# Two-layer block: differential attention, state-space and Fourier mixing, feed-forward

A Trainium2 kernel in Tile, and a series of changes to it. Each change is traced through the code, then its result is given.

For each of two layers the kernel normalises and projects 1280 tokens, runs Fourier and state-space mixers as filler beside the projection, then attention, an output projection and a feed-forward stage. Tensor engine products run largely on high and low float32r halves of an fp32 value; vector, scalar and gpsimd do the elementwise work, and Q, K and mixer results pass through DRAM tiles. Pools give each tag a fixed number of slots: in attention PSUM is two two-bank `s` tiles and four one-bank `b` tiles. Generators such as `glu` and `mod_pe` are advanced by `self.step(fill)` between pieces of the main work and drained before the scope closes. Dependencies are tracked per tile, so waits come from reads, writes and slot reuse in the order of the code.

## The inputs

The reference program's inputs, by name, type and shape:

~~~text
x: float32 [1, 1024, 1024]
c: float32 [1, 1024]
ctx: float32 [1, 256, 1024]
c_ctx: float32 [1024]
w_mod: float32 [2, 1024, 6144]
b_mod: float32 [2, 6144]
g_norm1: float32 [2, 1024]
w_in: float32 [2, 1024, 2048]
g_qnorm: float32 [2, 64]
g_knorm: float32 [2, 64]
lam_q1: float32 [2, 64]
lam_k1: float32 [2, 64]
lam_q2: float32 [2, 64]
lam_k2: float32 [2, 64]
g_subln: float32 [2, 128]
ssm_a_re: float32 [2, 2, 16, 64]
ssm_a_im: float32 [2, 2, 16, 64]
ssm_log_dt: float32 [2, 2, 16]
ssm_b_re: float32 [2, 2, 16, 64, 16]
ssm_b_im: float32 [2, 2, 16, 64, 16]
ssm_c_re: float32 [2, 2, 16, 16, 64]
ssm_c_im: float32 [2, 2, 16, 16, 64]
ssm_d: float32 [2, 256]
w_glu: float32 [2, 256, 256]
b_glu: float32 [2, 256]
w_fnet: float32 [2, 4, 64, 64]
w_out: float32 [2, 1024, 1024]
g_norm2: float32 [2, 1024]
w_ff1: float32 [2, 1024, 4096]
w_ff2: float32 [2, 4096, 1024]
~~~

## The kernel

This version passes the check below. Parts that the changes do not touch are left out, as marked.

~~~python
import math
from itertools import chain
from contextlib import ExitStack, contextmanager, nullcontext
import numpy as np
import concourse.bacc as bacc
import concourse.bass as bass
import concourse.tile as tile
from concourse import mybir
from concourse.bass_utils import run_bass_kernel_spmd
from concourse.masks import make_identity
F32 = mybir.dt.float32
F32R = mybir.dt.float32r
BF16 = mybir.dt.bfloat16
I32 = mybir.dt.int32
AF = mybir.ActivationFunctionType
ALU = mybir.AluOpType
AX = mybir.AxisListType
DEPTH = 2
D = 1024
SEQ = 1024
CTX = 256
TOK = SEQ + CTX
NH = 4
DH = 64
SG = 16
SN = 64
SP = 16
NCH = TOK // 8
FF = 4096
EPS = 1e-6
KD = D // 128
GROUPS = ((0, 512), (512, 512), (1024, 256))
_INS = ('x', 'c', 'ctx', 'c_ctx', 'w_mod', 'b_mod', 'g_norm1', 'w_in', 'g_qnorm', 'g_knorm',
# ... lines 34 to 58 left out
class Block:
    def __init__(self, ctx, tc, io, out):
        self.tc, self.nc, self.io, self.out = tc, tc.nc, io, out
        self.pools = {}
        self.n = 0
        self.smtag = 'sm'
        ctx.enter_context(self.scope(cst=1, psm=1, s5=16, kv=4, w4=8, r2=3, t2=4))
        self.pools['pd'] = ctx.enter_context(tc.tile_pool(name='pd', bufs=1, space=bass.MemoryType.DRAM))
    @contextmanager
    def scope(self, psum=None, **bufs):
        old = dict(self.pools)
        with ExitStack() as ctx:
            for n, b in bufs.items():
                self.pools[n] = ctx.enter_context(self.tc.tile_pool(name=self.nm(n + '_'), bufs=b, reuse_waits='tile'))
            for n, b in (psum or {}).items():
                self.pools[n] = ctx.enter_context(self.tc.tile_pool(
                    name=self.nm(n + '_'), bufs=b, space=bass.MemoryType.PSUM, reuse_waits='tile'))
            yield
        self.pools = old
    def dense(self, f, **bufs):
        return self.scope(psum={'b': 8 - f, 'f': f}, **bufs)
    def nm(self, s):
        self.n += 1
        return f'{s}{self.n}'
    def tl(self, pool, shape, dt=F32):
        return self.pools[pool].tile(list(shape), dt, tag=pool, name=self.nm(pool + '_t'))
    def s5(self, shape, dt=F32):
        return self.tl('s5', shape, dt)
    def w4(self, shape, dt=F32):
        return self.tl('w4', shape, dt)
    def r2(self, shape=(128, 512), dt=F32):
        return self.tl('r2', shape, dt)
    def t2(self, shape=(128, 512), dt=F32):
        return self.tl('t2', shape, dt)
    def bg(self, shape, dt=F32):
        return self.tl('bg', shape, dt)
    def pb(self, shape=(128, 512)):
        return self.tl('b', shape)
    def pf(self, shape=(128, 512)):
        return self.tl('f' if 'f' in self.pools else 'b', shape)
    def psmall(self, shape, tag, bufs, dt=F32):
        return self.pools['psm'].tile(list(shape), dt, tag=tag, name=self.nm(tag), bufs=bufs)
    def sm(self, cols, dt=F32):
        return self.psmall([128, 32], self.smtag, 5, dt)[:, 0:cols]
    def c1(self, shape, name, dt=F32):
        return self.pools['cst'].tile(list(shape), dt, tag=name, name=self.nm(name))
    def dram(self, shape, name):
        return self.pools['pd'].tile(list(shape), F32, tag=name, name=name)
    def rsqrt(self, x, y, n):
        self.nc.gpsimd.tensor_tensor(y, x, self.mhalf[:, 0:n], ALU.pow)
# ... lines 109 to 122 left out
    def cmul(self, eng, o, a, b, t):
        eng.tensor_tensor(t[0], a[0], b[0], ALU.mult)
        eng.tensor_tensor(t[1], a[1], b[1], ALU.mult)
        eng.tensor_tensor(t[2], a[0], b[1], ALU.mult)
        eng.tensor_tensor(t[3], a[1], b[0], ALU.mult)
        eng.tensor_tensor(o[0], t[0], t[1], ALU.subtract)
        eng.tensor_tensor(o[1], t[2], t[3], ALU.add)
    def split(self, raw, h, l, eng=None):
        self.nc.scalar.copy(h, raw)
        (eng or self.nc.vector).tensor_tensor(l, raw, h, ALU.subtract)
    def load_raw(self):
# ... lines 134 to 167 left out
        return raw, rows, bm, scr, ab
    def setup(self, rows, bm):
        nc, io = self.nc, self.io
        self.idn = self.c1([128, 128], 'idn')
# ... lines 172 to 208 left out
    def lambdas(self):
        nc, io = self.nc, self.io
        lam = self.bg((128, 4, 2, 64))
        for j, n in enumerate(('lam_q1', 'lam_k1', 'lam_q2', 'lam_k2')):
            nc.sync.dma_start(lam[:, j].rearrange('p l d -> p (l d)'),
                              io[n].rearrange('(o l) d -> o (l d)', o=1).to_broadcast([128, 128]))
        pr = self.bg((128, 2, 2, 64))
        for j in range(2):
            nc.vector.tensor_tensor(pr[:, j], lam[:, 2 * j], lam[:, 2 * j + 1], ALU.mult)
        s = self.sm(4)
        nc.vector.reduce_sum(s.rearrange('p (j l) -> p j l', j=2), pr, axis=AX.X)
        e = self.sm(4)
        self.exp_exact(e, s, 4)
        self.nlam = self.c1([128, 2], 'nlam')
# ... lines 223 to 227 left out
    def xtiles(self):
        t = [self.tl('kv', [128, 2, TOK]) for _ in range(4)]
        return [t[k // 2][:, k % 2] for k in range(KD)]
    def load_x(self, raws):
        nc, io = self.nc, self.io
        X = self.xtiles()
        ssq = self.c1([128, 10], 'ssq0')
        rb = []
        for g, (s, w) in enumerate(GROUPS):
            nt = w // 128
            raw = raws[g * 4:g * 4 + nt]
            for t, r in enumerate(raw):
                jk = self.tl('qk', [128, D], BF16)
                nc.scalar.activation(jk, r, AF.Square, accum_out=ssq[:, g * 4 + t:g * 4 + t + 1])
            for k in range(KD):
                p = self.pb()
                for t in range(nt):
                    nc.tensor.transpose(p[:, t * 128:(t + 1) * 128], raw[t][:, k * 128:(k + 1) * 128], self.idn)
                if k % 2:
                    nc.vector.tensor_copy(X[k][:, s:s + w], p[:, :w])
                else:
                    nc.scalar.copy(X[k][:, s:s + w], p[:, :w])
        ms, rs = self.sm(10), self.sm(10)
        nc.vector.tensor_scalar(ms, ssq, 1.0 / D, EPS, ALU.mult, ALU.add)
        self.rsqrt(ms, rs, 10)
        for g, (s, w) in enumerate(GROUPS):
            rb.append(self.norm_rb(rs[:, g * 4:], w))
        return X, rb
    def mod_apply(self, l, j0, nb, pv):
        nc = self.nc
        mod = self.mod[l][:, j0:j0 + nb, :]
        bs = self.bmod[:, l, j0:j0 + nb].unsqueeze(2).to_broadcast([128, nb, 2])
        nc.vector.tensor_tensor(mod, pv[:, :, 0:2], bs, ALU.add)
        if pv.shape[2] == 4:
            nc.vector.tensor_tensor(mod, pv[:, :, 2:4], mod, ALU.add)
        for m, gn in ((1, self.gn1), (4, self.gn2)):
            lo, hi = max(j0, m * 8), min(j0 + nb, m * 8 + 8)
            if lo < hi:
                nc.vector.scalar_tensor_tensor(self.am[l][m // 4][:, lo - m * 8:hi - m * 8], self.mod[l][:, lo:hi, :], 1.0,
                                               gn[:, l, lo - m * 8:hi - m * 8].unsqueeze(2).to_broadcast([128, hi - lo, 2]),
                                               ALU.add, ALU.mult)
    def mod_first(self, l):
# ... lines 270 to 278 left out
        self.cw = self.c1([128, KD, 32], 'cw')
        nc.gpsimd.memset(self.cw, 0.0)
        nc.vector.tensor_copy(self.cw[:, :, 0:2], ca)
        for b in range(2):
            ps = [self.pf((4, 512)) for _ in range(2)]
            for k in range(KD):
# ... lines 285 to 294 left out
                for j in range(2):
                    for e in range(2):
                        nc.tensor.matmul(ps[j], cs[:, k], w[e][:, j * 512:j * 512 + 512],
                                         start=(k == 0 and e == 0), stop=(k == KD - 1 and e == 1))
            pt = self.pb((128, 8, 4))
            for j in range(2):
                o = self.tl('qk', (4, 512))
# ... lines 302 to 305 left out
        return W0
    def mod_rest(self, l, blocks, wt, at, dve, n=512, gate=False):
        nc, io = self.nc, self.io
        nb = n // 128
# ... lines 310 to 326 left out
        for b in blocks:
# ... lines 328 to 331 left out
            for k in range(KD):
# ... lines 333 to 335 left out
                for v in range(2):
# ... lines 337 to 342 left out
                    else:
                        pr = (w if v else wt([128, n])[:, 0:n]) if k else acc[v]
                        nc.gpsimd.tensor_tensor(pr, w, c.to_broadcast([128, n]), ALU.mult)
                        if k:
                            nc.gpsimd.tensor_tensor(acc[v], acc[v], pr, ALU.add)
                if k % 2 == 1:
                    yield
                if prev is not None and k == 3:
                    reduce(*prev)
                    prev = None
# ... lines 353 to 355 left out
        yield
    def mod_pe(self, l, blocks):
        nc, io = self.nc, self.io
        bursts = [(b, hf) for b in blocks for hf in range(2)]
        def load(i):
            b, hf = bursts[i]
            ws = []
            for q in range(4):
                w = self.tl('t2' if i % 2 else ('r2', 'r2', 'r2', 'mw')[q], [128, 512])
                nc.sync.dma_start(w, io['w_mod'][l, (hf * 4 + q) * 128:(hf * 4 + q + 1) * 128, b * 512:b * 512 + 512])
                ws.append(w)
            return ws
        nxt = load(0)
        yield
        for i, (b, hf) in enumerate(bursts):
            ws = nxt
            if i + 1 < len(bursts):
                nxt = load(i + 1)
            if hf == 0:
                p = self.pb()
            for q in range(4):
                nc.tensor.matmul(p[q * 32:q * 32 + 32], self.cw[:, hf * 4 + q], ws[q], start=(hf == 0), stop=(hf == 1),
                                 skip_group_check=True)
            yield
            if hf:
                o = self.bg((128, 512))
                nc.scalar.copy(o, p)
                pt = self.pb((128, 4, 4, 32))
                for j in range(4):
                    nc.tensor.transpose(pt[:, j].rearrange('p q v -> p (q v)'), o[:, j * 128:j * 128 + 128], self.idn)
                r = self.sm(8).rearrange('p (j v) -> p j v', v=2)
                nc.vector.reduce_sum(r, pt[:, :, :, 0:2].rearrange('p j q v -> p j v q'), axis=AX.X)
                self.mod_apply(l, b * 4, 4, r)
                yield
    def norm_rb(self, rs, w):
        nc = self.nc
        dg = self.t2()
        for t in range(w // 128):
            nc.vector.tensor_scalar(dg[:, t * 128:(t + 1) * 128], self.idn, rs[:, t:t + 1], None, ALU.mult)
        rb = self.pb()
        nc.tensor.matmul(rb[:, :w], self.ones, dg[:, :w], start=True, stop=True)
        return rb
    def norm_stats(self, X, s, w):
        nc = self.nc
        nt = w // 128
        acc = []
        for k in range(KD):
            q = self.tl('acc' if k == 1 else 't2', (128, 512))
            nc.scalar.activation(q[:, :w], X[k][:, s:s + w], AF.Square)
            if k < 2:
                acc.append(q)
            else:
                a, eng = (acc[1], nc.gpsimd) if k in (3, 5) else (acc[0], nc.vector)
                eng.tensor_tensor(a[:, :w], a[:, :w], q[:, :w], ALU.add)
                if k == KD - 1:
                    nc.vector.tensor_tensor(acc[0][:, :w], acc[0][:, :w], acc[1][:, :w], ALU.add)
            yield
        ps = self.pb((128, nt))
        for t in range(nt):
            nc.tensor.matmul(ps[:, t:t + 1], acc[0][:, t * 128:(t + 1) * 128], self.ones[:, 0:1],
                             start=(t == 0), stop=(t == nt - 1), skip_group_check=True)
        ms, rs = self.sm(nt), self.sm(nt)
        nc.vector.tensor_scalar(ms, ps, 1.0 / D, EPS, ALU.mult, ALU.add)
        self.rsqrt(ms, rs, nt)
        yield
        yield self.norm_rb(rs, w)
    def norm(self, X, H, L, s, w, A, B):
        for rb in self.norm_stats(X, s, w):
            yield
        self.norm_apply(X, H, L, s, w, rb[:, :w], A, B)
        yield
    def norm_apply(self, X, H, L, s, w, rb, A, B, shared=True):
        nc = self.nc
        v = 0 if s < SEQ else 1
        for k in range(KD):
            t = self.t2()
            nc.vector.scalar_tensor_tensor(t[:, :w], X[k][:, s:s + w], A[:, k, v:v + 1], rb, ALU.mult, ALU.mult)
            nc.scalar.activation(H[k][:, s:s + w], t[:, :w], AF.Identity, bias=B[:, k, v:v + 1])
            if shared and k in (1, 4):
                nc.scalar.activation(t[:, :w], t[:, :w], AF.Identity, bias=B[:, k, v:v + 1])
                nc.gpsimd.tensor_tensor(L[k][:, s:s + w], t[:, :w], H[k][:, s:s + w], ALU.subtract)
            else:
                nc.vector.scalar_tensor_tensor(L[k][:, s:s + w], t[:, :w], B[:, k, v:v + 1], H[k][:, s:s + w],
                                               ALU.add, ALU.subtract)
    def norm1(self, X, rb, between):
        with self.tc.high_priority():
            W0 = self.mod_first(0)
            H, L = self.pairs()
            chunks = ((0, 256), (256, 256), (512, 512), (1024, 256))
            for s, w in chunks[:1]:
                self.norm_apply(X, H, L, s, w, rb[0][:, s:s + w], self.am[0][0], self.mod[0][:, 0:8, :], False)
        for s, w in chunks[1:]:
            o = s % 512
            self.norm_apply(X, H, L, s, w, rb[s // 512][:, o:o + w], self.am[0][0], self.mod[0][:, 0:8, :], False)
            if s == 256:
                for _ in between:
                    pass
        return H, L, W0
    def pairs(self):
        t = [self.s5([128, TOK], F32R) for _ in range(2 * KD)]
        return t[0:4] + t[8:12], t[4:8] + t[12:16]
    def spill(self, X):
        for k in range(KD):
            self.nc.sync.dma_start(self.XD[k], X[k])
    def rope_tables(self, l):
# ... lines 461 to 464 left out
        self.gq, self.rope = [], []
        for j, n in enumerate(('g_qnorm', 'g_knorm')):
            g = self.c1([128, 64], f'g{j}')
            nc.sync.dma_start(g, io[n][l:l + 1, :].to_broadcast([128, 64]))
            if j == 0:
                nc.vector.tensor_scalar(g, g, DH ** -0.5, None, ALU.mult)
            self.gq.append(g)
            gs = self.c1([128, 64], 'gs')
            nc.vector.tensor_scalar(gs[:, 0:32], g[:, 32:64], -1.0, None, ALU.mult)
# ... lines 474 to 478 left out
            self.rope.append(tb)
    def qk_post(self, p, j, t, dst):
        nc = self.nc
        v = nc.vector
# ... lines 483 to 498 left out
        v.tensor_tensor(dst, dst, rs.unsqueeze(2).to_broadcast([128, 8, 64]), ALU.mult)
    def stack(self, dst, x):
        nc = self.nc
        p = self.pb((128, 4, 128))
        for h in range(NH):
            nc.tensor.transpose(p[:, h], x[:, 2 * h:2 * h + 2].rearrange('p m d -> p (m d)'), self.idn)
        st = [self.t2((128, 4, 128), F32R) for _ in range(2)]
        self.split(p, *st)
        for e in range(2):
            nc.sync.dma_start(dst[e], st[e].bitcast(F32))
    def in_weights(self, l, j, ks=range(KD), eng=None):
        W = []
        for k in ks:
            r = self.r2()
            self.fetched = self.nc.sync.dma_start(r, self.io['w_in'][l, k * 128:(k + 1) * 128, j * 512:(j + 1) * 512])
            w = self.w4([128, 2, 512], F32R)
            self.split(r, w[:, 0], w[:, 1], eng)
            W.append(w)
        return W
    def in_proj(self, l, H, L, V, W0, pre):
# ... lines 519 to 521 left out
        for j in (3, 1, 0):
            W = W0 if j == 3 else self.in_weights(l, j)
            for t in range(10):
# ... lines 525 to 536 left out
                if j < 2:
                    q = self.tl('qk', (128, 8, 64))
                    self.qk_post(p.rearrange('p (h d) -> p h d', h=8), j, t, q)
                    late.append(([self.KD[:, e, :, ts].rearrange('h p c -> p h c') if j else
                                  self.QD[t, e].rearrange('p (h c) -> p h c', h=NH) for e in range(2)], q))
                else:
                    f = self.t2()
                    nc.scalar.copy(f[:, :cols], p[:, :cols])
                    if t < 8:
                        nc.sync.dma_start(self.UF[0:SEQ].rearrange('(p i) c -> i p c', i=8)[7 - t], f)
                    else:
                        for i4 in range(4):
                            r = SEQ + (15 - t - (t - 8) * 3 - i4) * 32
                            nc.sync.dma_start(self.UF[r:r + 32, 0:cols], f[i4 * 32:i4 * 32 + 32, :cols])
                if len(late) > 2:
                    self.stack(*late.pop(0))
                yield
        W = self.in_weights(l, 2)
        for half in range(2):
            for t in range(10):
                ts = slice(t * 128, (t + 1) * 128)
                p = self.pb()
                n = 0
                for k in range(4 * half, 4 * half + 4):
# ... lines 561 to 563 left out
                if half == 0:
                    if t % 5 == 0:
                        V.append(self.tl('kv', [128, 5, 512]))
                    nc.scalar.copy(V[t // 5][:, t % 5], p)
                else:
                    v = V[t // 5][:, t % 5]
                    nc.vector.tensor_tensor(v, v, p, ALU.add)
                if t % 2 and late:
                    self.stack(*late.pop(0))
                if t % 2:
                    yield
    def attention(self, l, V):
        nc = self.nc
        ST = []
        def load_k(h):
            ST.append([self.s5([128, TOK], F32R) for _ in range(2)])
            for m in range(2):
                for e in range(2):
                    nc.sync.dma_start(ST[h][m][e * 64:e * 64 + 64].bitcast(F32), self.KD[h, e, m * 64:m * 64 + 64])
        def load_q(t, pool='qs'):
            QS = [self.tl(pool, [128, 2, 4, 128], F32R) for _ in range(2)]
            for e in range(2):
                src = self.QD[t, e].rearrange('(m d) c -> d m c', m=2)
                for r in range(2):
                    dst = QS[e][r * 64:r * 64 + 64].rearrange('p m h c -> p m (h c)')
                    nc.sync.dma_start(dst.bitcast(F32), src)
            return QS
        def scores(h, t, QS, n):
            full = t < 8
            def product(dst, m, a, b):
                for e in range(2):
                    nc.tensor.matmul(dst, QS[e][:, m, h], ST[h][m][:, a:b], start=(e == 0), stop=(e == 1))
            C = self.pb((128, 2, CTX))
            for m in range(2):
                product(C[:, m], m, SEQ, TOK)
            mx = self.psmall([128, 2, 2], 'mx', 4)
            sm = self.psmall([128, 2, 2], 'es', 5)
            nc.vector.tensor_reduce(mx[:, :, 0], C, AX.X, ALU.max, negate=True)
            PR = [E[m][n % 4] for m in range(2)]
            for m in range(2):
                if full:
                    S = self.tl('s', [128, SEQ])
                    for a in (0, 512):
                        product(S[:, a:a + 512], m, a, a + 512)
                    nc.vector.tensor_reduce(mx[:, m, 1:2], S, AX.X, ALU.max, negate=True)
                    nc.vector.tensor_tensor(mx[:, m, 0:1], mx[:, m, 0:1], mx[:, m, 1:2], ALU.min)
                    nc.scalar.activation(PR[m][:, 0:SEQ], S, AF.Exp, bias=mx[:, m, 0:1], accum_out=sm[:, m, 1:2])
                nc.scalar.activation(PR[m][:, SEQ:TOK], C[:, m], AF.Exp, bias=mx[:, m, 0:1], accum_out=sm[:, m, 0:1])
            if full:
                nc.vector.tensor_tensor(sm[:, :, 0], sm[:, :, 0], sm[:, :, 1], ALU.add)
            return PR, sm
        def combine(h, t, PR, sm):
            k0 = 0 if t < 8 else SEQ
            r = self.psmall([128, 2], 'rr', 4)
            nc.vector.reciprocal(r, sm[:, :, 0])
            nc.vector.scalar_tensor_tensor(r[:, 1:2], sm[:, 0, 0:1], r[:, 1:2], self.nlam[:, l:l + 1], ALU.mult, ALU.mult)
            k1 = TOK - (512 if l else 0)
            nc.vector.scalar_tensor_tensor(PR[0][:, k0:k1], PR[1][:, k0:k1], r[:, 1:2], PR[0][:, k0:k1], ALU.mult, ALU.add)
            if k1 < TOK:
                nc.gpsimd.tensor_scalar(PR[1][:, k1:], PR[1][:, k1:], r[:, 1:2], None, ALU.mult)
                nc.gpsimd.tensor_tensor(PR[0][:, k1:], PR[0][:, k1:], PR[1][:, k1:], ALU.add)
            return PR[0], r[:, 0:1]
        def values(h, t, PR, r0, AX4, ssq, n):
            WT = WTS[n % 2]
            full = t < 8
            po = self.pb((128, 384))
            o = po[:, 256:384]
            for s, w in ((SEQ, CTX), (0, 512), (512, 512))[:3 if full else 1]:
                p = po[:, 0:256] if s == SEQ else self.pb()
                for c in range(0, w, 128):
                    nc.tensor.transpose(p[:, c:c + 128], PR[:, s + c:s + c + 128], self.idn)
                nc.scalar.copy(WT[:, s:s + w], p[:, :w])
            ks = (8, 9, 0, 1, 2, 3, 4, 5, 6, 7)[:10 if full else 2]
            for c, kt in enumerate(ks):
                nc.tensor.matmul(o, WT[:, kt * 128:(kt + 1) * 128], V[kt // 5][:, kt % 5, h * 128:(h + 1) * 128],
                                 start=(c == 0), stop=(c == len(ks) - 1))
            nc.vector.tensor_scalar(AX4[:, h], o, r0, None, ALU.mult)
            jk = self.tl('jk', [128, 128])
            nc.scalar.activation(jk, AX4[:, h], AF.Square, accum_out=ssq[:, h:h + 1])
            if h == NH - 1:
                ms, rs = self.sm(4), self.sm(4)
                nc.vector.tensor_scalar(ms, ssq, 1.0 / 128, EPS, ALU.mult, ALU.add)
                self.rsqrt(ms, rs, 4)
                nc.gpsimd.tensor_tensor(AX4, AX4, rs.unsqueeze(2).to_broadcast([128, NH, 128]), ALU.mult)
        def finish(t, AX4, pool='ot'):
            p = self.pb((128, 4, 128))
            for a in range(NH):
                nc.tensor.transpose(p[:, a], AX4[:, a], self.idn)
            OT = self.tl(pool, [128, 4, 128])
            nc.scalar.activation(OT, p, AF.Copy, scale=self.gsub[:, l:l + 1])
            nc.sync.dma_start(self.MD[0:NH, :, t * 128:(t + 1) * 128].rearrange('h p c -> p h c'), OT)
# ... lines 655 to 660 left out
        E = [[self.s5([128, TOK]) for _ in range(4)] for _ in range(2)]
        ww = self.tl('kv', [128, 2, TOK])
        WTS = [ww[:, i] for i in range(2)]
        for i, t in enumerate(order):
            QS = nxt
# ... lines 666 to 685 left out
    def ssm_setup(self, scr, raw):
        nc, io = self.nc, self.io
        v = nc.vector
        N = 32
# ... lines 690 to 720 left out
        PW = self.bg([128, 9, 2, N])
# ... lines 722 to 749 left out
        for l in range(2):
            ls = slice(l * 16, l * 16 + 16)
            PT = self.bg([128, 2, 8, 2, SG])
# ... lines 753 to 757 left out
        WT = self.tl('pt', [128, 26, 2, N])
# ... lines 759 to 768 left out
        for l in range(2):
            for b in (0, 4):
                WS = self.tl('pu', [128, 4, 52, 2])
                nc.scalar.copy(WS, WT[:, :, :, l * 16 + b * 2:l * 16 + b * 2 + 8].rearrange('p k j (b g) -> p b (k j) g', g=2))
                nc.sync.dma_start(self.WD[l][b:b + 4].rearrange('b p k j g -> p b (k j g)'), WS.rearrange('p b k g -> p b (k g)'))
    def ssm_weights(self, l, dma):
# ... lines 775 to 789 left out
        BB = self.bg([128, 2, SG, SP])
# ... lines 791 to 793 left out
        CC = self.bg([128, 2, SG, SP])
# ... lines 795 to 802 left out
    def ssm_params(self, l, eng, eng2):
        nc = self.nc
        PT = self.tl('pt', [128, 2, 8, 2, SG])
# ... lines 806 to 808 left out
        def products(b):
            gs = slice(b * 2, b * 2 + 2)
            sh = [128, 2, 8, SP]
            BW = self.tl('bw', [128, 264])
            BC = BW[:, 0:160].rearrange('p (e g q) -> p e g q', e=5, g=2)
            WT = BW[:, 160:264].rearrange('p (k j g) -> p j g k', k=26, j=2)
# ... lines 815 to 821 left out
            BV = self.bg([128, 2, 2, 128])
            R = self.bg([128, 2, 2, 128])
# ... lines 824 to 834 left out
        def kernels(b, BC, WT, BV, R):
            g0 = b * 2
            VT = self.tl(small, [128, 2, 2, 128])
# ... lines 838 to 842 left out
            KF = self.tl(small, [16, 2, 15 * SP])
# ... lines 844 to 861 left out
        def twists(b, BC, WT, BV, R):
            TB = self.tl(small, [128, 2, 2, NCH])
# ... lines 864 to 891 left out
    def ssm(self, l):
        nc, io = self.nc, self.io
        last = l == DEPTH - 1
        c0 = 32 if last else 0
        work = self.tl('kv', [128, 2, 8, NCH])
        HH = work[:, 0]
        ut = self.tl('kv', [128, 2560])
        U = ut[:, 0:2048].rearrange('c (j f) -> c j f', j=8)
        for h in range(2):
            nc.sync.dma_start(U[:, :, h * 128:h * 128 + 128],
                              self.UF[0:SEQ, h * 128:h * 128 + 128].rearrange('(c j) f -> c j f', j=8))
        def x1(i, part=128):
            return work[0:part, 1, 2 * i:2 * i + 2]
        def load(b):
            PA = self.tl('pa', [128, 2, 5, 128])
            nc.sync.dma_start(PA[:, :, 1:5], self.PD[l][b])
            kw = self.KW[l][b]
            for g in range(2):
                w = kw[:, g, 0:128]
                w = bass.AP(w.tensor, w.offset, [(SP, 8), *w.ap])
                nc.sync.dma_start(PA[:, g, 0], w)
            CS = self.bg([128, 2, 2, NCH])
            nc.sync.dma_start(CS, self.CD[l][b])
            return PA, CS
        def states(b, PA, CS):
            g0 = b * 2
            uc = ut[0:32, 2304:2560].rearrange('c (j f) -> c j f', j=8)
            nc.sync.dma_start(uc, self.UF[SEQ:TOK, g0 * 16:g0 * 16 + 32].rearrange('(j c) f -> c j f', c=32))
            UC = x1(2, 32)[:, :, 0:128]
            UM = ut[:, 2048:2304].rearrange('c (g f) -> c g f', g=2)
            for dst, src in ((UC, uc), (UM, U[:, :, g0 * 16:g0 * 16 + 32])):
                for g in range(2):
                    nc.scalar.copy(dst[:, g].rearrange('c (j q) -> c j q', j=8), src[:, :, g * 16:g * 16 + 16])
            p = self.pf((128, 2, NCH))
            for g in range(2):
                nc.tensor.transpose(p[:, g, 0:32], UC[:, g], self.idn[0:32, 0:32])
                nc.tensor.transpose(p[:, g, 32:160], UM[:, g], self.idn)
            UT = x1(b % 2)
            nc.scalar.copy(UT, p)
            VS = self.bg([128, 2, 2, NCH])
            for g in range(2):
                p = self.pf((128, 2, NCH))
                for j in range(2):
                    nc.tensor.matmul(p[:, j], PA[:, g, 1 + j], UT[:, g], start=True, stop=True)
                nc.scalar.copy(VS[0:64, :, g], p[0:64])
                nc.scalar.copy(VS[64:128, :, g, 0:32], p[64:128, :, 0:32][:, :, ::-1])
                nc.scalar.copy(VS[64:128, :, g, 32:160], p[64:128, :, 32:160][:, :, ::-1])
            cos = CS[:, 0].unsqueeze(1).to_broadcast([128, 2, 2, NCH])
            sin = CS[:, 1].unsqueeze(1).to_broadcast([128, 2, 2, NCH])
            T1, T2, Z = (self.bg([128, 2, 2, NCH]) for _ in range(3))
            nc.gpsimd.tensor_tensor(T1, VS, cos, ALU.mult)
            nc.gpsimd.tensor_tensor(T2, VS, sin, ALU.mult)
            nc.vector.tensor_tensor(VS[:, 0], T1[:, 0], T2[:, 1], ALU.add)
            nc.vector.tensor_tensor(VS[:, 1], T1[:, 1], T2[:, 0], ALU.subtract)
            for j in range(2):
                for g in range(2):
                    nc.vector.tensor_tensor_scan(Z[:, j, g], self.rho[:, l * 16 + g0 + g:l * 16 + g0 + g + 1].to_broadcast([128, NCH]),
                                                 VS[:, j, g], 0.0, ALU.mult, ALU.add)
            nc.gpsimd.tensor_tensor(T1, Z, cos, ALU.mult)
            nc.gpsimd.tensor_tensor(T2, Z, sin, ALU.mult)
            S = VS
            nc.vector.memset(S[0:64, :, :, 0:1], 0.0)
            nc.vector.memset(S[64:128, :, :, 31:32], 0.0)
            for j, op in enumerate((ALU.subtract, ALU.add)):
                a, c = T1[:, j], T2[:, 1 - j]
                nc.vector.tensor_tensor(S[0:64, j, :, 1:160], a[0:64, :, 0:159], c[0:64, :, 0:159], op)
                if not last:
                    nc.vector.tensor_tensor(S[64:128, j, :, 0:31], a[64:128, :, 0:31][:, :, ::-1],
                                            c[64:128, :, 0:31][:, :, ::-1], op)
                nc.vector.tensor_tensor(S[64:128, j, :, 32:160], a[64:128, :, 31:159][:, :, ::-1],
                                        c[64:128, :, 31:159][:, :, ::-1], op)
            return PA, UT, S
        def readout(b, PA, UT, S):
            g0 = b * 2
            y = self.pf((128, 2, NCH))
            for g in range(2):
                nc.tensor.matmul(y[:, g, c0:], PA[:, g, 0], UT[:, g, c0:], start=True, stop=False)
                nc.tensor.matmul(y[:, g, c0:], PA[:, g, 3], S[:, 0, g, c0:], start=False, stop=False)
                nc.tensor.matmul(y[:, g, c0:], PA[:, g, 4], S[:, 1, g, c0:], start=False, stop=True)
            yv = y[:, :, c0:]
            sq, y4 = (x1(2 + i)[:, :, c0:] for i in range(2))
# ... lines 973 to 984 left out
        for b in range(9):
            cur = (b, states(b, *nxt)) if b < 8 else None
            yield
            if prev is not None:
                readout(prev[0], *prev[1])
            if b < 7:
# ... lines 991 to 994 left out
    def glu(self, l):
        nc, io = self.nc, self.io
        last = l == DEPTH - 1
        c0 = 32 if last else 0
        hh = self.tl('kv', [128, 2, 8, NCH])
        hT = [hh[:, b] for b in range(2)]
        for b in range(2):
            nc.sync.dma_start(hT[b][:, :, c0:], self.HD[b * 8:b * 8 + 8, :, :, c0:].rearrange('g q i c -> (g q) i c'))
        wg = self.w4((128, 2, 256))
        nc.sync.dma_start(wg, io['w_glu'][l].rearrange('(k p) c -> p k c', p=128))
        for o in range(2):
            for (s, w) in GROUPS[:2 if last else 3]:
                hv = [hT[k][:, s // 128:s // 128 + 4, 32:160] if s < SEQ else hT[k][:, :, 0:32] for k in range(2)]
                sh = (128, 4, 128) if s < SEQ else (128, 8, 32)
                z = self.pb(sh)
                for k in range(2):
                    nc.tensor.matmul(z, wg[:, k, o * 128:o * 128 + 128], hv[k], start=(k == 0), stop=(k == 1))
                th = self.w4(sh)
                nc.scalar.activation(th, z, AF.Tanh, bias=self.bgl[:, l, o:o + 1])
                nc.vector.scalar_tensor_tensor(th, th, 1.0, hv[o], ALU.add, ALU.mult)
                nc.sync.dma_start(self.MD[4 + o][:, s:s + w], th.rearrange('p a b -> p (a b)'))
            yield
    def fnet(self, l):
# ... lines 1018 to 1030 left out
        BD = self.tl('fb', [128, 2, 256])
        nc.vector.tensor_copy(BD.rearrange('p h c -> p (h c)'), p.rearrange('p h s c -> p (h s c)'))
        MM = self.tl('kv', [128, 2, TOK])
        M = [MM[:, b] for b in range(2)]
# ... lines 1035 to 1050 left out
        for hf in range(2):
            X = [self.bg([128, 512]) for _ in range(2)]
            for e in range(2):
                nc.scalar.copy(X[e], ps[hf][e])
            P, Q = self.pf((128, 2, 256)), self.pf((128, 2, 256))
# ... lines 1056 to 1072 left out
        if not last:
# ... lines 1074 to 1077 left out
            for hf in range(2):
# ... lines 1079 to 1081 left out
                X = self.bg([128, 512])
# ... lines 1083 to 1092 left out
    def out_proj(self, l, fill):
        nc, io = self.nc, self.io
        groups = GROUPS if l < DEPTH - 1 else ((0, 512), (512, 256), (768, 256))
        X = self.xtiles()
        H, L = self.pairs()
        wo = io['w_out'][l].rearrange('(k p) c -> p k c', p=128)
        def mix(g):
            s, w = groups[g]
            for k in range(KD):
                r = self.r2()
                nc.sync.dma_start(r[:, :w], self.MD[k][:, s:s + w])
                self.split(r[:, :w], H[k][:, s:s + w], L[k][:, s:s + w])
        def weights(c):
            W = [self.tl('w4' if c < 4 else 'wo', [128, KD, 128], F32R) for _ in range(2)]
            for a in range(2):
                r = self.r2((128, 4, 128))
                nc.sync.dma_start(r, wo[:, a * 4:a * 4 + 4, c * 128:(c + 1) * 128])
                self.split(r, W[0][:, a * 4:a * 4 + 4], W[1][:, a * 4:a * 4 + 4])
            return W
        W = {0: weights(0)}
# ... lines 1113 to 1139 left out
    def ffn(self, l, X, H, L, pre, fill, tail):
# ... lines 1141 to 1145 left out
        def up(f):
            W = [self.w4([128, KD, 128], F32R) for _ in range(2)]
            for a in range(2):
                r = self.r2((128, 4, 128))
                self.fetched = nc.sync.dma_start(r, w1[:, a * 4:a * 4 + 4, f * 128:(f + 1) * 128])
                self.split(r, W[0][:, a * 4:a * 4 + 4], W[1][:, a * 4:a * 4 + 4])
            return W
        def first(W, hid, g):
            s, w = GROUPS[g]
            p = self.pb()
            q = 0
            for k in range(KD):
                for a, b in ((0, H), (0, L), (1, H)):
                    nc.tensor.matmul(p[:, :w], W[a][:, k], b[k][:, s:s + w], start=(q == 0), stop=(q == 23))
                    q += 1
            t = self.t2()
            nc.scalar.activation(t[:, :w], p[:, :w], AF.Relu)
            nc.vector.tensor_tensor(t[:, :w], p[:, :w], t[:, :w], ALU.mult)
            self.split(t[:, :w], hid[0][:, s:s + w], hid[1][:, s:s + w])
        def down(f):
            W = [self.w4([128, D], F32R) for _ in range(2)]
            for a in range(2):
                r = self.r2()
                nc.sync.dma_start(r, w2[f * 128:(f + 1) * 128, a * 512:(a + 1) * 512])
                self.split(r, W[0][:, a * 512:(a + 1) * 512], W[1][:, a * 512:(a + 1) * 512])
            return W
        def second(parts, c, g):
            s, w = GROUPS[g]
            cs = slice(c * 128, (c + 1) * 128)
            p = self.pb()
            n = 3 * len(parts)
            for q in range(n):
                hid, W = parts[q // 3]
                a, b = ((0, 0), (0, 1), (1, 0))[q % 3]
                nc.tensor.matmul(p[:, :w], W[a][:, cs], hid[b][:, s:s + w], start=(q == 0), stop=(q == n - 1))
            xs = X[c][:, s:s + w]
            nc.vector.scalar_tensor_tensor(xs, p[:, :w], self.mod[l][:, 40 + c, g // 2:g // 2 + 1], xs, ALU.mult, ALU.add)
# ... lines 1183 to 1239 left out
    def store_part(self, X, o, i, a, copy):
        p = self.pb()
        for k in range(4):
            self.nc.tensor.transpose(p[:, k * 128:(k + 1) * 128], X[a * 4 + k][:, i * 128:(i + 1) * 128], self.idn)
        copy(o[:, a * 512:(a + 1) * 512], p)
# ... lines 1245 to 1266 left out
    def step(self, gen, n=1):
        old, self.smtag = self.smtag, 'smf'
        for _ in range(n):
            next(gen, None)
        self.smtag = old
    def mixers(self, l):
        if l == 0:
            with self.scope(pt=1, bh=2, bw=3):
                yield from self.ssm_params(0, self.nc.gpsimd, self.nc.vector)
        with self.scope(fb=1, ft=2):
            yield from self.fnet(l)
        with self.scope(pa=2):
            yield from self.ssm(l)
    def early(self, l):
        with self.scope(bg=3, ac=4):
            yield from self.mod_rest(l, range(12), self.bg, lambda z: self.tl('ac', z), lambda b, v: True, gate=True)
        with self.scope(bg=4, bw=1, pt=1):
            self.ssm_weights(l, self.nc.sync)
            yield
            yield from self.ssm_params(l, self.nc.gpsimd, self.nc.gpsimd)
    def run(self):
        W0 = [None] * DEPTH
        tail = None
        for l in range(DEPTH):
            with self.dense(4, bg=7, qk=3, rope=1, rt=2):
                fill = self.mixers(l)
                if l == 0:
                    raw, rows, bm, scr, ab = self.load_raw()
                    self.setup(rows, bm)
                    with self.scope(pt=1, pu=2):
                        late = self.ssm_setup(scr, ab)
                        self.step(late)
                        X, rb = self.load_x(raw)
                        H, L, W0[0] = self.norm1(X, rb, late)
                    with self.tc.issue_after(self.fetched.ins):
                        self.spill(X)
                    self.smtag = 'smf'
                    self.ssm_weights(0, self.nc.sync)
                    self.lambdas()
                    self.smtag = 'sm'
                V = []
                self.rope_tables(l)
                for n, _ in enumerate(self.in_proj(l, H, L, V, W0[l], tail)):
                    if n >= (9 if l else 0):
                        self.step(fill)
                self.step(fill, 1000)
            with self.scope(psum={'s': 2, 'b': 4}, qs=4, ax=3, ot=2, jk=1, bg=1, mw=1):
                fill = [self.glu(l)]
                if l == 0:
                    fill.append(self.mod_pe(0, range(4, 12)))
                fill = chain(*fill)
                for n, _ in enumerate(self.attention(l, V)):
                    if n % 4:
                        self.step(fill)
                self.step(fill, 1000)
            with self.dense(1, wo=8, acc=1):
                fill = iter(())
                X, H, L, pre = self.out_proj(l, fill)
                self.step(fill, 100)
            with self.dense(2 - l, hid=4):
                fill = self.early(1) if l == 0 else iter(())
                tail = self.norm_next(1, X, H, L, W0) if l == 0 else self.store(X)
                self.ffn(l, X, H, L, pre, fill, tail)
def kernel(**inputs):
    arrays = {n: np.ascontiguousarray(inputs[n]) for n in _INS}
    arrays.update(_constants())
    nc = bacc.Bacc('TRN2', target_bir_lowering=False, num_devices=1,
                   dynamic_dma_scratch_size=4096)
    io = {n: nc.dram_tensor(f'in_{n}_dram', list(a.shape), F32, kind='ExternalInput').ap() for n, a in arrays.items()}
    shape = list(arrays['x'].shape)
    out = nc.dram_tensor('out_0_dram', shape, F32, kind='ExternalOutput').ap()
    with tile.TileContext(nc, schedule_with_timeline_sim=True) as tc, ExitStack() as ctx:
        Block(ctx, tc, io, out).run()
    if not nc.is_finalized():
        nc.finalize()
    res = run_bass_kernel_spmd(nc, [{f'in_{n}_dram': a for n, a in arrays.items()}], core_ids=[0])
    return res.results[0]['out_0_dram']
~~~

## The check

Each version is built for the chip and then run in the instruction-level simulator with its race detector on. The run must end, and the outputs must be finite and agree with the reference within bounds. A version can fail by a data race (a PSUM bank conflict among them), a semaphore race, a deadlock, NaN or inf, wrong values, a read of memory that it has not written, or a refusal by the build. The simulator fills memory that was never written with NaN and refuses most reads of bytes that still belong to an earlier tile. Tile gives a tile its slot at its first write; tiles of one tag take their slots in the order in which the code first writes them, while other ready work may be reordered; a deadlock over slots is found when the kernel is built.

## Change 1, to the kernel above

~~~diff
--- before.py
+++ after.py
@@ -939,16 +939,16 @@
             cos = CS[:, 0].unsqueeze(1).to_broadcast([128, 2, 2, NCH])
             sin = CS[:, 1].unsqueeze(1).to_broadcast([128, 2, 2, NCH])
             T1, T2, Z = (self.bg([128, 2, 2, NCH]) for _ in range(3))
-            nc.gpsimd.tensor_tensor(T1, VS, cos, ALU.mult)
-            nc.gpsimd.tensor_tensor(T2, VS, sin, ALU.mult)
+            nc.vector.tensor_tensor(T1, VS, cos, ALU.mult)
+            nc.vector.tensor_tensor(T2, VS, sin, ALU.mult)
             nc.vector.tensor_tensor(VS[:, 0], T1[:, 0], T2[:, 1], ALU.add)
             nc.vector.tensor_tensor(VS[:, 1], T1[:, 1], T2[:, 0], ALU.subtract)
             for j in range(2):
                 for g in range(2):
                     nc.vector.tensor_tensor_scan(Z[:, j, g], self.rho[:, l * 16 + g0 + g:l * 16 + g0 + g + 1].to_broadcast([128, NCH]),
                                                  VS[:, j, g], 0.0, ALU.mult, ALU.add)
-            nc.gpsimd.tensor_tensor(T1, Z, cos, ALU.mult)
-            nc.gpsimd.tensor_tensor(T2, Z, sin, ALU.mult)
+            nc.vector.tensor_tensor(T1, Z, cos, ALU.mult)
+            nc.vector.tensor_tensor(T2, Z, sin, ALU.mult)
             S = VS
             nc.vector.memset(S[0:64, :, :, 0:1], 0.0)
             nc.vector.memset(S[64:128, :, :, 31:32], 0.0)
@@ -1313,10 +1313,10 @@
             with self.scope(psum={'s': 2, 'b': 4}, qs=4, ax=3, ot=2, jk=1, bg=1, mw=1):
                 fill = [self.glu(l)]
                 if l == 0:
-                    fill.append(self.mod_pe(0, range(4, 12)))
+                    fill.insert(0, self.mod_pe(0, range(4, 12)))
                 fill = chain(*fill)
                 for n, _ in enumerate(self.attention(l, V)):
-                    if n % 4:
+                    if n % 4 and (l == 0 or n > 9):
                         self.step(fill)
                 self.step(fill, 1000)
             with self.dense(1, wo=8, acc=1):
~~~

The change moves the four products that form T1 and T2 in states from gpsimd to vector, puts mod_pe ahead of glu in the layer-0 attention fill, and delays layer-1 fill steps until n exceeds 9. Two things are to be checked: whether the kv, b, bg, r2 and t2 slots taken under the new fill order free without a cycle, and whether T1 and T2 hold finished products when read.

`V` holds two kv tiles, `ww` one and glu's `hh` one: four against `kv=4`, in either fill order. Even bursts of mod_pe take three r2 tiles and one mw, odd bursts four t2, which are exactly those pools; `load(i + 1)` reuses slots last read by burst i - 1's four matmuls, earlier in the code. `o` is read by four transposes before the next `o`. mod_pe's `p` keeps a b slot over yields, while scores holds one b tile, values two, and neither yields: three of four. In layer 1 `self.step(fill, 1000)` still drains glu. Every slot wait points backwards, so no circle forms.

VS is filled by six scalar copies, then vector writes T1 and T2 and reads them in the add and subtract. The Trainium skill (VectorE: DVE Perf Modes) says the pipeline drain does not make such a read safe; the tracked write-to-read dependency does. The second products follow both VS updates and the four scans into Z. No vector instruction of states has two SBUF inputs that start in different quadrants, so states cannot begin the quadrant hang.

Verdict: it passes the check.

Result: the version passed the check.

## Change 2, to the kernel above

~~~diff
--- before.py
+++ after.py
@@ -577,9 +577,12 @@
         ST = []
         def load_k(h):
             ST.append([self.s5([128, TOK], F32R) for _ in range(2)])
-            for m in range(2):
-                for e in range(2):
-                    nc.sync.dma_start(ST[h][m][e * 64:e * 64 + 64].bitcast(F32), self.KD[h, e, m * 64:m * 64 + 64])
+            for e in range(2):
+                src = self.KD[h, e].rearrange('(m d) c -> d m c', m=2)
+                for r in range(2):
+                    nc.sync.dma_start(ST[h][e][r * 64:r * 64 + 64, 0:SEQ].rearrange('d (m c) -> d m c', m=2).bitcast(F32),
+                                      src[:, :, r * 512:r * 512 + 512])
+                nc.sync.dma_start(ST[h][e][:, SEQ:TOK].bitcast(F32), self.KD[h, e, :, SEQ:TOK])
         def load_q(t, pool='qs'):
             QS = [self.tl(pool, [128, 2, 4, 128], F32R) for _ in range(2)]
             for e in range(2):
@@ -590,24 +593,42 @@
             return QS
         def scores(h, t, QS, n):
             full = t < 8
-            def product(dst, m, a, b):
-                for e in range(2):
-                    nc.tensor.matmul(dst, QS[e][:, m, h], ST[h][m][:, a:b], start=(e == 0), stop=(e == 1))
-            C = self.pb((128, 2, CTX))
-            for m in range(2):
-                product(C[:, m], m, SEQ, TOK)
+            if full:
+                C = self.pb((128, 2, CTX))
+                S = [self.tl('s', [128, SEQ]) for _ in range(2)]
+            else:
+                C = self.tl('s', [128, SEQ]).rearrange('p (m c) -> p m c', m=2)[:, :, 0:CTX]
+            def product(r, m, q):
+                rows = slice(r * 64, r * 64 + 64)
+                if m == 2:
+                    m, a, w, dst = r, SEQ, CTX, C[:, r]
+                else:
+                    a, w, dst = m * 512, 512, S[m][:, r * 512:r * 512 + 512]
+                e, f = ((0, 0), (1, 0), (0, 1))[q]
+                return nc.tensor.matmul(dst, QS[e][rows, m, h], ST[h][f][rows, a:a + w], start=(q == 0), stop=(q == 2))
+            if full:
+                work = [[(r, m, q) for m in ms for q in range(3)] for r, ms in enumerate(((2, 0, 1), (0, 2, 1)))]
+            else:
+                work = [[(r, 2, q) for q in range(3)] for r in range(2)]
+            at = [0, 0]
+            first = True
+            while work[0] or work[1]:
+                r = 0 if work[0] and (not work[1] or at[0] <= at[1]) else 1
+                x = work[r].pop(0)
+                at[r] += 288 if x[1] == 2 else 544
+                ins = product(*x)
+                if not first:
+                    self.tc.keep_in_program_order(ins)
+                first = False
             mx = self.psmall([128, 2, 2], 'mx', 4)
             sm = self.psmall([128, 2, 2], 'es', 5)
             nc.vector.tensor_reduce(mx[:, :, 0], C, AX.X, ALU.max, negate=True)
             PR = [E[m][n % 4] for m in range(2)]
             for m in range(2):
                 if full:
-                    S = self.tl('s', [128, SEQ])
-                    for a in (0, 512):
-                        product(S[:, a:a + 512], m, a, a + 512)
-                    nc.vector.tensor_reduce(mx[:, m, 1:2], S, AX.X, ALU.max, negate=True)
+                    nc.vector.tensor_reduce(mx[:, m, 1:2], S[m], AX.X, ALU.max, negate=True)
                     nc.vector.tensor_tensor(mx[:, m, 0:1], mx[:, m, 0:1], mx[:, m, 1:2], ALU.min)
-                    nc.scalar.activation(PR[m][:, 0:SEQ], S, AF.Exp, bias=mx[:, m, 0:1], accum_out=sm[:, m, 1:2])
+                    nc.scalar.activation(PR[m][:, 0:SEQ], S[m], AF.Exp, bias=mx[:, m, 0:1], accum_out=sm[:, m, 1:2])
                 nc.scalar.activation(PR[m][:, SEQ:TOK], C[:, m], AF.Exp, bias=mx[:, m, 0:1], accum_out=sm[:, m, 0:1])
             if full:
                 nc.vector.tensor_tensor(sm[:, :, 0], sm[:, :, 0], sm[:, :, 1], ALU.add)
~~~

The change lays K out by split part in ST, computes scores as three 64-row products per half in an interleaved order, and takes both S tiles up front. Two things are to be checked: whether the groups of C[:, 0] and C[:, 1] never interleave within one PSUM bank, and whether the rows and columns load_k writes in ST[h][f] match the map and half that product reads.

For a full tile `C = self.pb((128, 2, CTX))` is 2 × 256 fp32 values, 2048 bytes: one PSUM bank. Following `at`, the products (r, m, q) go out as (0,2,0), (1,0,0), (0,2,1), (1,0,1), (0,2,2), (0,0,0), (1,0,2), (0,0,1), (1,2,0). So C[:, 0] closes before C[:, 1] opens, and the groups do not interleave in issue order.

However, (0,2,2) contracts rows 0-63 and (1,2,0) rows 64-127: two row tiles of the array, both writing all 128 partitions of that bank. The Trainium skill (PSUM — Partial Sum Buffer) says different row tiles cannot access one bank at the same time and leaves the synchronisation to software. `self.tc.keep_in_program_order(ins)` by its name asks for issue order and not for a wait, and C's first reader, the reduction, stands after the loop. The three products between are distance, not a wait.

load_k puts part e of map r in row half r of ST[h][e], columns SEQ:TOK, and part e, half r of map m in the same rows at column m * 512, exactly what product reads. The unordered writes to C's bank are a data race.

Verdict: it fails with a data race.

Result: the version failed with a data race.

~~~text
PsumBankConflict: PSUM bank conflict (core 0): PE WRITE(b_t775_3923) and the earlier PE WRITE(b_t775_3923) both use PSUM bank 4, partitions 0-31, and nothing orders them: the earlier instruction is PE instruction #1482 and engine PE is only synchronized with PE instructions through #1462. PSUM collision: two Tensor Engine matmuls from different row tiles (stationary operands at SBUF partitions 0 and 64, tiling mode 64x128) write the same PSUM bank quadrant (partitions 0-127 and 0-127) without ordering. The PE array runs different row tiles of one tiling mode concurrently; on trn2 this is NRT error 1004 (PSUM_COLLISION) at 4 or more fp32 columns per matmul and silently wrong sums at 1-2 columns. Order the two with a semaphore wait, or put them on different banks. (neuron-cc's scheduler fences such pairs, in a pass concourse does not run; Tile serializes the accesses to each PSUM bank.)
[cut]
~~~

## Change 3, to the kernel above

~~~diff
--- before.py
+++ after.py
@@ -577,9 +577,12 @@
         ST = []
         def load_k(h):
             ST.append([self.s5([128, TOK], F32R) for _ in range(2)])
-            for m in range(2):
-                for e in range(2):
-                    nc.sync.dma_start(ST[h][m][e * 64:e * 64 + 64].bitcast(F32), self.KD[h, e, m * 64:m * 64 + 64])
+            for e in range(2):
+                src = self.KD[h, e].rearrange('(m d) c -> d m c', m=2)
+                for r in range(2):
+                    nc.sync.dma_start(ST[h][e][r * 64:r * 64 + 64, 0:SEQ].rearrange('d (m c) -> d m c', m=2).bitcast(F32),
+                                      src[:, :, r * 512:r * 512 + 512])
+                nc.sync.dma_start(ST[h][e][:, SEQ:TOK].bitcast(F32), self.KD[h, e, :, SEQ:TOK])
         def load_q(t, pool='qs'):
             QS = [self.tl(pool, [128, 2, 4, 128], F32R) for _ in range(2)]
             for e in range(2):
@@ -590,12 +593,18 @@
             return QS
         def scores(h, t, QS, n):
             full = t < 8
-            def product(dst, m, a, b):
-                for e in range(2):
-                    nc.tensor.matmul(dst, QS[e][:, m, h], ST[h][m][:, a:b], start=(e == 0), stop=(e == 1))
+            def latent(S, m):
+                for q, (e, f) in enumerate(((0, 0), (1, 0), (0, 1))):
+                    for r in range(2):
+                        rows = slice(r * 64, r * 64 + 64)
+                        ins = nc.tensor.matmul(S[:, r * 512:r * 512 + 512], QS[e][rows, m, h],
+                                               ST[h][f][rows, m * 512:m * 512 + 512], start=(q == 0), stop=(q == 2))
+                        if q or r:
+                            self.tc.keep_in_program_order(ins)
             C = self.pb((128, 2, CTX))
             for m in range(2):
-                product(C[:, m], m, SEQ, TOK)
+                for e in range(2):
+                    nc.tensor.matmul(C[:, m], QS[e][:, m, h], ST[h][m][:, SEQ:TOK], start=(e == 0), stop=(e == 1))
             mx = self.psmall([128, 2, 2], 'mx', 4)
             sm = self.psmall([128, 2, 2], 'es', 5)
             nc.vector.tensor_reduce(mx[:, :, 0], C, AX.X, ALU.max, negate=True)
@@ -603,8 +612,7 @@
             for m in range(2):
                 if full:
                     S = self.tl('s', [128, SEQ])
-                    for a in (0, 512):
-                        product(S[:, a:a + 512], m, a, a + 512)
+                    latent(S, m)
                     nc.vector.tensor_reduce(mx[:, m, 1:2], S, AX.X, ALU.max, negate=True)
                     nc.vector.tensor_tensor(mx[:, m, 0:1], mx[:, m, 0:1], mx[:, m, 1:2], ALU.min)
                     nc.scalar.activation(PR[m][:, 0:SEQ], S, AF.Exp, bias=mx[:, m, 0:1], accum_out=sm[:, m, 1:2])
~~~

The change lays K out by split part in ST and computes the latent scores as three 64-row products per half, keeping the full-row products for the context scores. Two things are to be checked: whether the two interleaved groups in latent write separate PSUM banks of S, and whether the rows load_k writes to ST[h][m][:, SEQ:TOK] are those the products into C[:, m] contract with QS[e][:, m, h].

S is [128, 1024] fp32, two banks of 512 columns. In latent, r = 0 writes columns 0-511 from rows 0-63 and r = 1 writes columns 512-1023 from rows 64-127. Each bank therefore has a single row tile and a single group with q = 0, 1, 2, so the interleaving is safe and the first place holds.

KD[h, e] has map m in rows m * 64 to m * 64 + 63, as the removed loads show. The new `ST[h][e][:, SEQ:TOK]` copies all 128 rows, so in the context columns the tile index is the split part and the row half is the map. The products into C[:, m] still read `ST[h][m][:, SEQ:TOK]` with the tile index as the map. `QS[e][:, m, h]` holds part e of map m's query in both row halves.

Summed over e, C[:, 0] is the map 0 query against part 0 of both maps' keys added together, and C[:, 1] the map 1 query against the low parts of both. Every byte is written, so nothing is NaN, but all context scores are wrong.

Verdict: it gives wrong values.

Result: the version gave wrong values.

~~~text
output 0 (1, 1024, 1024): relative error 5.102e-01 (under 2e-2 is asked for); farthest at (0, 224, 372): -105.36528778076172 for -17.96966552734375
~~~

## Change 4, to the kernel above

~~~diff
--- before.py
+++ after.py
@@ -577,9 +577,13 @@
         ST = []
         def load_k(h):
             ST.append([self.s5([128, TOK], F32R) for _ in range(2)])
-            for m in range(2):
-                for e in range(2):
-                    nc.sync.dma_start(ST[h][m][e * 64:e * 64 + 64].bitcast(F32), self.KD[h, e, m * 64:m * 64 + 64])
+            for e in range(2):
+                src = self.KD[h, e].rearrange('(m d) c -> d m c', m=2)
+                for r in range(2):
+                    rows = slice(r * 64, r * 64 + 64)
+                    nc.sync.dma_start(ST[h][e][rows, 0:SEQ].rearrange('d (m c) -> d m c', m=2).bitcast(F32),
+                                      src[:, :, r * 512:r * 512 + 512])
+                    nc.sync.dma_start(ST[h][r][e * 64:e * 64 + 64, SEQ:TOK].bitcast(F32), src[:, r, SEQ:TOK])
         def load_q(t, pool='qs'):
             QS = [self.tl(pool, [128, 2, 4, 128], F32R) for _ in range(2)]
             for e in range(2):
@@ -590,24 +594,42 @@
             return QS
         def scores(h, t, QS, n):
             full = t < 8
-            def product(dst, m, a, b):
-                for e in range(2):
-                    nc.tensor.matmul(dst, QS[e][:, m, h], ST[h][m][:, a:b], start=(e == 0), stop=(e == 1))
-            C = self.pb((128, 2, CTX))
-            for m in range(2):
-                product(C[:, m], m, SEQ, TOK)
+            if full:
+                C = self.pb((128, 2, CTX))
+                S = [self.tl('s', [128, SEQ]) for _ in range(2)]
+            else:
+                C = self.tl('s', [128, SEQ]).rearrange('p (m c) -> p m c', m=2)[:, :, 0:CTX]
+            def product(r, m, q):
+                rows = slice(r * 64, r * 64 + 64)
+                if m == 2:
+                    m, a, w, dst = r, SEQ, CTX, C[:, r]
+                else:
+                    a, w, dst = m * 512, 512, S[m][:, r * 512:r * 512 + 512]
+                e, f = ((0, 0), (1, 0), (0, 1))[q]
+                return nc.tensor.matmul(dst, QS[e][rows, m, h], ST[h][f][rows, a:a + w], start=(q == 0), stop=(q == 2))
+            if full:
+                work = [[(r, m, q) for m in ms for q in range(3)] for r, ms in enumerate(((2, 0, 1), (0, 2, 1)))]
+            else:
+                work = [[(r, 2, q) for q in range(3)] for r in range(2)]
+            at = [0, 0]
+            first = True
+            while work[0] or work[1]:
+                r = 0 if work[0] and (not work[1] or at[0] <= at[1]) else 1
+                x = work[r].pop(0)
+                at[r] += 288 if x[1] == 2 else 544
+                ins = product(*x)
+                if not first:
+                    self.tc.keep_in_program_order(ins)
+                first = False
             mx = self.psmall([128, 2, 2], 'mx', 4)
             sm = self.psmall([128, 2, 2], 'es', 5)
             nc.vector.tensor_reduce(mx[:, :, 0], C, AX.X, ALU.max, negate=True)
             PR = [E[m][n % 4] for m in range(2)]
             for m in range(2):
                 if full:
-                    S = self.tl('s', [128, SEQ])
-                    for a in (0, 512):
-                        product(S[:, a:a + 512], m, a, a + 512)
-                    nc.vector.tensor_reduce(mx[:, m, 1:2], S, AX.X, ALU.max, negate=True)
+                    nc.vector.tensor_reduce(mx[:, m, 1:2], S[m], AX.X, ALU.max, negate=True)
                     nc.vector.tensor_tensor(mx[:, m, 0:1], mx[:, m, 0:1], mx[:, m, 1:2], ALU.min)
-                    nc.scalar.activation(PR[m][:, 0:SEQ], S, AF.Exp, bias=mx[:, m, 0:1], accum_out=sm[:, m, 1:2])
+                    nc.scalar.activation(PR[m][:, 0:SEQ], S[m], AF.Exp, bias=mx[:, m, 0:1], accum_out=sm[:, m, 1:2])
                 nc.scalar.activation(PR[m][:, SEQ:TOK], C[:, m], AF.Exp, bias=mx[:, m, 0:1], accum_out=sm[:, m, 0:1])
             if full:
                 nc.vector.tensor_tensor(sm[:, :, 0], sm[:, :, 0], sm[:, :, 1], ALU.add)
~~~

The change reorganises ST, computes latent and context scores as three 64-row products per half in an interleaved order, and takes both S tiles up front. Two things are to be checked: whether ST[h][f][rows, SEQ:TOK] as load_k fills it holds split part f of map r, as product uses it, and whether the groups of C[:, 0] and C[:, 1] never interleave within one PSUM bank.

load_k fills the context columns by `ST[h][r][e * 64:e * 64 + 64, SEQ:TOK]` from `src[:, r, SEQ:TOK]`: the tile index is the map, the row half the part. product reads `ST[h][f][rows, a:a + w]` at SEQ as part f of map r, but finds part r of map f. For r = 0, f = 1 it gets the high part of map 1. This is a fault of values, visible only when outputs are compared after the run.

C is 2 × 256 fp32, one 2 KiB bank. The counts in `at` give the order (0,2,0), (1,0,0), (0,2,1), (1,0,1), (0,2,2), (0,0,0), (1,0,2), (0,0,1), (1,2,0) for (r, m, q). The group of C[:, 0] ends in issue order before that of C[:, 1] begins. Yet (0,2,2) uses rows 0-63 and (1,2,0) rows 64-127, different row tiles that may run concurrently and must not meet in one bank. `self.tc.keep_in_program_order(ins)` by its name fixes issue order, and the loop names no wait between the two. The race detector meets this during the first full scores, before any comparison.

Verdict: it fails with a data race.

Result: the version failed with a data race.

~~~text
PsumBankConflict: PSUM bank conflict (core 0): PE WRITE(b_t775_3931) and the earlier PE WRITE(b_t775_3931) both use PSUM bank 4, partitions 0-31, and nothing orders them: the earlier instruction is PE instruction #1480 and engine PE is only synchronized with PE instructions through #1462. PSUM collision: two Tensor Engine matmuls from different row tiles (stationary operands at SBUF partitions 0 and 64, tiling mode 64x128) write the same PSUM bank quadrant (partitions 0-127 and 0-127) without ordering. The PE array runs different row tiles of one tiling mode concurrently; on trn2 this is NRT error 1004 (PSUM_COLLISION) at 4 or more fp32 columns per matmul and silently wrong sums at 1-2 columns. Order the two with a semaphore wait, or put them on different banks. (neuron-cc's scheduler fences such pairs, in a pass concourse does not run; Tile serializes the accesses to each PSUM bank.)
[cut]
~~~
